# A change to a kernel

A Trainium2 kernel in raw Bass. Each change is traced through the code before it is run; then its result is given, and at the end why.

## The inputs

From the reference program:

~~~python
D_MODEL = 2048
BATCH = 1
SEQ = 256
DEPTH = 2
GRID_W = 64
CTX_LEN = 256
N_EVEN = (DEPTH + 1) // 2
N_ODD = DEPTH // 2
POOL_WINDOWS = (2, 4, 8, 16)
N_POOL = 4
POOL_W = D_MODEL // 2
POOL_GROUP = POOL_W // N_POOL
RWKV_W = D_MODEL // 2
RWKV_HEAD = 64
RWKV_HEADS = RWKV_W // RWKV_HEAD
LORA_W = 64
GN_EPS = 64e-5
ATT_HEADS = 16
HEAD_DIM = D_MODEL // ATT_HEADS
KV_HEADS = 4
GROUP = ATT_HEADS // KV_HEADS
ATT_W = ATT_HEADS * HEAD_DIM
KV_W = KV_HEADS * HEAD_DIM
AXIS_DIM = HEAD_DIM // 2
ROPE_THETA = 10000.0
Q_BLOCK = 128
EV_GATE_W = POOL_W + RWKV_W
EV_IN = POOL_W + 3 * RWKV_W + 4 * LORA_W + EV_GATE_W
EV_SPLITS = (POOL_W, POOL_W + RWKV_W, POOL_W + 2 * RWKV_W, POOL_W + 3 * RWKV_W,
             POOL_W + 3 * RWKV_W + 2 * LORA_W, POOL_W + 3 * RWKV_W + 4 * LORA_W)
OD_IN = ATT_W + 2 * KV_W + ATT_W
DEEPNORM_ALPHA = (2 * DEPTH) ** 0.25
DEEPNORM_BETA = (8 * DEPTH) ** -0.25
DEPTH_2 = 1
N_MEM = 256
D_MIX = D_MODEL
GROUP_W = D_MIX // 4
GLA_HEADS = 4
def setup_inputs(seed=0):
    out = dict(first_inputs(seed))
    for name, value in second_inputs(seed + 1).items():
        if name != "x":
            out[name + "_2"] = value
    return out
def setup_inputs(seed=0):
    import zlib
    import numpy as np
    out = dict(_drawn_inputs(seed))
    spreads = {}
    factors = {'c_ctx': 2.729,
     'mod_b': 8.0,
     'pool_scale': 8.0,
     'rw_mu_lora': 4.712,
     'rw_w2': 8.0,
     'rw_a0': 8.0,
     'rw_k_k': 8.0,
     'rw_k_a': 7.379,
     'rw_gn_g': 8.0,
     'rw_gn_b': 8.0,
     'q_norm_g': 8.0,
     'k_norm_g': 8.0,
     'gla_gk_b_2': 5.535,
     'gla_norm_g_2': 8.0,
     'hy_ffn_b1_2': 8.0,
     'hy_ffn_b2_2': 7.44,
     'hy_sin_freq_2': 8.0,
     'grp_norm_g_2': 4.238,
     'mem_norm_g_2': 8.0,
     'final_norm_g_2': 2.741}
    for name, (base, spread) in spreads.items():
        noise = np.random.default_rng([zlib.crc32(name.encode()), seed]).standard_normal(out[name].shape)
        drawn = base * np.exp(spread * noise) if base else spread * noise
        out[name] = __import__('jax').numpy.asarray(drawn.astype(out[name].dtype))
    for name, factor in factors.items():
        out[name] = (out[name] * factor).astype(out[name].dtype)
    return out
~~~

## The kernel

This version passes the check below. Parts that the changes do not touch are left out, as marked.

~~~python
from contextlib import ExitStack
import numpy as np
import concourse.bass as bass
from concourse import mybir
F32 = mybir.dt.float32
F32R = mybir.dt.float32r
ALU = mybir.AluOpType
ACT = mybir.ActivationFunctionType
AXX = mybir.AxisListType.X
P = 128
D = 2048
KT = D // P
# ... lines 13 to 21 left out
CHORES = (1, 3)
# ... lines 23 to 36 left out
    at, cols, off = {}, [], 0
# ... lines 38 to 41 left out
        at[name] = (off, a.shape[1])
# ... lines 43 to 85 left out
def constants_mix():
# ... lines 87 to 111 left out
    feats = np.concatenate([tt[:, None], np.cos(fa), -np.sin(fa)], 1)
    mask = np.ones((T, 1))
    mask[0] = 0.0
    return _pack([
# ... lines 116 to 119 left out
        ("feats", feats.T),
# ... lines 121 to 132 left out
for _n, _, _w in VECS:
# ... lines 134 to 139 left out
def lay_vectors(x):
    cols = [np.asarray(x[key], np.float32).reshape(-1, P).T for _, key, _ in VECS]
# ... lines 142 to 151 left out
LAT, CTX = 0, 1
# ... lines 153 to 162 left out
        self.ap, self.at, self.end = ap, base, end
    def take(self, n):
        a, self.at = self.at, self.at + n
# ... lines 166 to 172 left out
    def at(self, *name):
        return self.named.get(name) or self.unknown(name)
# ... lines 175 to 180 left out
class Eng:
    def __init__(self, e, table, sem):
        self.e, self.table, self.sem, self.had, self.tail = e, table, sem, {}, None
    def on(self, sem):
        self.sem = sem
    def n(self, *names, sem=None, by=1):
        s = sem or self.sem
        c = self.table.counts[s] = self.table.counts.get(s, 0) + by
        for name in names:
            self.table.named[name] = (s, c)
        if sem is None:
            self.tail = (s, c)
        return self.table.sems.get(s), by
    def here(self, *name):
        self.table.named[name] = self.tail
    def last(self):
        return self.tail
    def wait_ge(self, sem, count):
        if self.e is not None and self.had.get(sem, 0) < count:
            self.had[sem] = count
            self.e.wait_ge(self.table.sems[sem], count)
# ... lines 202 to 239 left out
        self.slot, self.use, self.base, self.m, self.n, self.after = slot, use, base, m, n, after
        self.name = (slot, use)
class Group:
    def __init__(self, act_, kt, tiles, w, c0, n, kind, args, done, is_feats, rot):
        self.act, self.kt, self.tiles, self.w, self.c0, self.n = act_, kt, tiles, w, c0, n
        self.kind, self.args, self.done, self.feats, self.rot = kind, args, done, is_feats, rot
# ... lines 246 to 248 left out
        self.c0, self.kind, self.args, self.bank = c0, kind, args, None
# ... lines 250 to 253 left out
class Unit:
    def __init__(self, group, k, m, half, last_half):
        self.group, self.k, self.m, self.half, self.last_half = group, k, m, half, last_half
# ... lines 257 to 269 left out
class Lane:
    def __init__(self, take):
        t = take
        self.r, self.v, self.kp, self.t1 = (t(256) for _ in range(4))
# ... lines 274 to 307 left out
    def cols(self, k, tl=None):
# ... lines 309 to 314 left out
    def cols(self, k, tl=None):
        c = slice(0, self.raw[k].shape[1]) if tl is None else slice(tl * P, tl * P + P)
        return self.hi[k][:, c], self.lo[k][:, c]
def layout(nc, ctx, I, out):
    M = Memory()
    M.I, M.out = I, out
    def sb(name, n):
        return ctx.enter_context(nc.sbuf_tensor(name, [P, n], F32))
# ... lines 323 to 326 left out
    M.bank = [ctx.enter_context(nc.psum_tensor(f"bank{i}", [P, 512], F32))[:] for i in range(2)]
    lanes = [ctx.enter_context(nc.psum_tensor(f"lane{i}", [P, 1536], F32))[:] for i in range(2)]
    M.bank += [a[:, 512 * i:512 * i + 512] for a in lanes for i in range(3)]
    M.pair = [a[:, 0:1024].rearrange("p (b n) -> p b n", b=2) for a in lanes]
    M.cm = sb("cm", cm_np.shape[1])[:]
    M.vec = sb("vec", NVEC)[:]
    M.vx = sb("vx", 16)[:]
    M.smod = sb("smod", KT * 32)[:]
    M.smv = M.smod.rearrange("p (k s) -> p k s", s=32)
    M.mrows = sb("mrows", 512)[:]
    M.modv = sb("modv", 192)[:]
    M.omu = sb("omu", 48)[:]
    M.gnb = sb("gnb", 8)[:]
    M.small = sb("small", 64)[:]
    M.st2 = sb("st2", 64)[:]
    M.ring = sb("ring", RING * PIECE)[:]
# ... lines 343 to 347 left out
    def R(ap):
        key = ap.offset, ap.shape[1]
        if key not in views:
            views[key] = nc.alloc_sbuf_tensor_at(f"r{key[0]}_{key[1]}", [P, key[1]], F32R, offset=arena_at + 4 * key[0])
        return views[key][:]
    at = lambda o, n: arena[:, o:o + n]
# ... lines 354 to 357 left out
    M.R, M.at = R, at
# ... lines 359 to 361 left out
    M.C = C
    M.ident, M.nh = C("ident"), C("neghalf")
    M.SI = [M.cm[:, cm_at[f"sc{d}"][0]:cm_at[f"sc{d}"][0] + 128] for d in range(2)]
    M.vcol = lambda name, i: M.vec[:, VEC_AT[name][0] + i:VEC_AT[name][0] + i + 1]
    M.v0 = lambda n, w: M.vec[:, VEC_AT[n][0]:VEC_AT[n][0] + w]
    M.w0h, M.a0h, M.omka, M.ps_h = M.small[:, 0:16], M.small[:, 16:32], M.small[:, 32:40], M.small[:, 48:56]
    M.mv = [M.modv[:, 96 * l:96 * l + 96].rearrange("p (f s) -> p f s", s=2) for l in range(2)]
    M.mb = [M.vec[:, VEC_AT["mod_b"][0] + 48 * l:VEC_AT["mod_b"][0] + 48 * l + 48] for l in range(2)]
# ... lines 370 to 372 left out
    M.modcol = modcol
    sp = Space(arena, 0, free_words)
    M.h0 = Pair("h0", sp.take(KT * SEQ2), sp.take(KT * SEQ2), KT, R)
    M.hT = M.h0.x
    mark_mix = KT * SEQ2 + 8 * SEQ2
    M.mix_r = at(KT * SEQ2, 8 * SEQ2).rearrange("p (k t) -> p k t", k=8)
    M.lora = [sp.take(256).rearrange("p (j n) -> p j n", j=2) for _ in range(2)]
    lraw = sp.take(2 * 516)
    M.tw, M.ta = sp.take(512), sp.take(512)
    seg2 = lambda ap: ap.rearrange("p (s t) -> p s t", s=2)
    M.wd_p, M.ad_p = seg2(lraw[:, 0:516]), seg2(lraw[:, 516:1032])
    M.rkv = [[seg2(sp.take(516)) for _ in range(3)] for _ in range(2)]
    M.sg = [sp.take(512) for _ in range(2)]
    M.o_d = [lraw[:, 0:512], lraw[:, 512:1024]]
    M.lane = [Lane(sp.take), Lane(sp.take)]
    M.stage = [sp.take(512) for _ in range(2)]
    M.spill = nc.dram_tensor("spill", [16, P, 512], F32, kind="Internal").ap()
    M.spill_mix = nc.dram_tensor("spill_mix", [8, P, 512], F32, kind="Internal").ap()
    assert sp.at <= XR, (sp.at, XR)
    M.parts = [(R(at(XR + i * PIECE, PIECE // 2)), R(at(XR + i * PIECE + PIECE // 2, PIECE // 2))) for i in range(3)]
    sp.at = mark_mix
    M.mix_p = sp.take(8 * SEQ2).rearrange("p (k t) -> p k t", k=8)
    M.x_tm = sp.take(4 * D).rearrange("p (t n) -> p t n", t=4)
    mark_pool = sp.at
    M.cpool = sp.take(cp_np.shape[1])
    M.cnt = [M.cpool[:, cp_at[f"cnt{g}"][0]:cp_at[f"cnt{g}"][0] + T].unsqueeze(1).to_broadcast([P, 2, T]) for g in range(4)]
    M.poolw = sp.take(2048).rearrange("p (g k n) -> p g k n", g=4, k=2)
    lo_at = [mark_mix + k * SEQ2 if k < 8 else KT * SEQ2 + (k - 8) * SEQ2 for k in range(KT)]
    M.mix = Tiles("mix", [at(lo_at[k], SEQ2) for k in range(KT)], [at(k * SEQ2, SEQ2) for k in range(KT)], R)
    PADW = 272
    M.edges = sp.take(24 * PADW).rearrange("p (s t) -> p s t", s=24)
    M.apad = [M.edges[:, 2 * i:2 * i + 2, :] for i in range(8)]
    M.sums = [[M.edges[:, 16 + 4 * j + 2 * i:18 + 4 * j + 2 * i, :] for i in range(2)] for j in range(2)]
    M.sgp = at(0, 8 * 512).rearrange("p (f t) -> p f t", f=8)
    assert sp.at + 2048 <= XR
    M.pooled = [[seg2(sp.take(512)) for _ in range(2)] for _ in range(2)]
    sp = Space(arena, mark_pool, XR)
    M.lng, M.lnb = sp.take(D), sp.take(D)
    M.dtmp = sp.take(512)
    lnst = sp.take(128)
    sp.at = XK + 2 * D + 3 * 2048
    M.gbc = [sp.take(D) for _ in range(2)]
    M.lnq = [lnst[:, 32 * tl:32 * tl + 32] for tl in range(4)]
    half_of = lambda side: lambda o: at(o + T * (1 - side), T)
    lat, ctx_ = half_of(LAT), half_of(CTX)
    M.h1l = Tiles("h1l", [lat(o) for o in lo_at], [lat(k * SEQ2) for k in range(KT)], R)
    M.h1c = Tiles("h1c", [ctx_(o) for o in lo_at], [ctx_(k * SEQ2) for k in range(KT)], R)
    M.xk = M.x_tm[:, 2:4, :]
    sp = Space(arena, XK + 2 * D, XR)
    M.ksb = sp.take(4 * 512).rearrange("p (t n) -> p t n", t=4)
    M.vsb = sp.take(4 * 512).rearrange("p (t n) -> p t n", t=4)
    M.kT = sp.take(4 * 512).rearrange("p (h t) -> p h t", h=4)
    qsb_ = sp.take(2 * D)
    M.qsb = qsb_.rearrange("p (t n) -> p t n", t=2)
    M.rtmp = [sp.take(512) for _ in range(3)]
    M.crope = sp.take(cr_np.shape[1])
    M.rope = lambda nm, tl, x: M.crope[:, cr_at[nm][0] + tl * 64 + 32 * x:cr_at[nm][0] + tl * 64 + 32 * x + 32] \
        .unsqueeze(1).to_broadcast([P, 4, 32])
    M.qg, M.kg = sp.take(P), sp.take(P)
    M.st1 = sp.take(64)
    M.gtmp = [sp.take(T) for _ in range(2)]
    M.gF = Tiles("gF", [ctx_(o) for o in lo_at], [qsb_[:, k * T:k * T + T] for k in range(KT)], R)
    M.qT = at(0, 2 * 4096).rearrange("p (h s t) -> p h s t", h=16, s=2)[:, :, 0, :]
    M.pS = [at(16384 + 512 * i, 512) for i in range(4)]
    M.pT = [at(16384 + 2048 + 1024 * i, 1024).rearrange("p (k q) -> p k q", k=4) for i in range(2)]
    M.gb1 = at(XK + 2 * D, D)
    M.lng1, M.lnb1 = at(XK + 3 * D, D), at(XK + 4 * D, D)
    M.hF = Pair("hF", at(0, 4096), at(4096, 4096), KT, R)
    rtm_ = at(RT, 4096)
    M.rtm = rtm_.rearrange("p (t n) -> p t n", t=2)
    sp = Space(arena, M3, XR)
# ... lines 444 to 447 left out
    M.X_ = X_
    M.xcol = lambda name, tl: cx[:, cx_at[name][0] + tl:cx_at[name][0] + tl + 1]
    mark3 = sp.at
    M.mF = Pair("mF", at(MF, 4096), at(0, 4096), KT, R)
    gp = Space(arena, GAP, GAP + 4096)
    M.qk = gp.take(4 * T).rearrange("p (f t) -> p f t", f=4)
    M.vg = gp.take(2 * 1024).rearrange("p (t n) -> p t n", t=2)
    M.oacc = gp.take(2 * 512).rearrange("p (t n) -> p t n", t=2)
    M.lr = [sp.take(T) for _ in range(2)]
    M.gkw = [sp.take(T) for _ in range(2)]
    M.lrr = sp.take(64).rearrange("p (t n) -> p t n", t=2)
    M.glg = sp.take(P)
    M.gk, M.gab, M.gbc_ = sp.take(T), sp.take(T), sp.take(T)
    M.gx = sp.take(4 * T)
    M.gx4 = [M.gx[:, T * i:T * i + T] for i in range(4)]
    M.sts = M.gx.rearrange("p (c n) -> p c n", c=8)
    M.qe, M.kd = sp.take(T), sp.take(T)
    M.scm = sp.take(512).rearrange("p (x t) -> p x t", x=4)
    M.gdc = sp.take(8)
    M.uf = sp.take(4 * T).rearrange("p (g t) -> p g t", g=4)
    M.zq_, M.kz_, M.kdz_ = sp.take(2 * T), sp.take(2 * T), sp.take(512)
    M.zq = M.zq_.rearrange("p (h t) -> p h t", h=2)
    M.kz = M.kz_.rearrange("p (h t) -> p h t", h=2)
# ... lines 471 to 518 left out
    M.pairs = {"mix": M.mix, "h1l": M.h1l, "h1c": M.h1c, "gF": M.gF, "hF0": M.hF, "hF16": M.hF, "hF32": M.hF, "mF": M.mF,
               "mT": M.mT, "oF": M.oF, "ff": M.ff}
    M.diag = {"dtmp": M.dtmp, "rtmp1": M.rtmp[1]}
    M.gate = {"gbc0": M.gbc[0], "gbc1": M.gbc[1], "gb1": M.gb1}
# ... lines 523 to 534 left out
def order_of_work():
    order = []
    def step(*s):
        order.append(s)
    fillings = [0] * NBANK
    def bank(turn):
        b = turn.next()
        fillings[b] += 1
        return b, fillings[b] - 1
# ... lines 544 to 558 left out
    def drain(gen):
        for _ in gen:
# ... lines 561 to 706 left out
                    break
                hp, sm, pc, h = ready_.pop(0)
                split_.append((hp, blocks(pc, 1024 * h, h == 1, [(sm, 8 * h + k) for k in range(8)])))
            if not split_:
                if not big_sums:
                    return
                yield False
                continue
            hp, u = split_.pop(0)
            for end in ev_blocks(u, ev_turn):
                if end and hp is not None and u.blocks[0][0].kind == "gate_in":
                    made[0] = hp
                yield end
    sources = [products(), modulations()]
    share = [0.0, 0.0]
    def fill(n):
        share[0] += n
        while share[0] >= 1 and sources:
            share[0] -= 1
            share[1] += MOD_SHARE
            i = 0
            if share[1] >= 1:
                share[1] -= 1
                i = len(sources) - 1
            end = next(sources[i], None)
            if end is None:
                sources.pop(i)
            if end:
                return
    def lane(d):
        for hp in range(HPS):
            while made[0] < hp:
                fill(1)
            for seg in range(2):
                for i, w in enumerate(unit(d, hp, seg)):
                    if i == 4 and d == 1 and seg == 0 and hp:
                        step("spill_mix", hp - 1)
                    yield w
            if d == 1:
                if hp == HPS - 1:
                    assert not sources
                step("combine", hp)
                combined[0] = hp
    def rows(act_, kt, tiles, w, c0, n, kind, args=(), done=None, rot=0):
        return Group(act_, kt, tiles, w, c0, n, kind, args, done, False, rot)
    def feats(act_, kt, w, c0, kind, args=(), done=None):
        return Group(act_, kt, [0, 1, 2, 3], w, c0, 512, kind, args, done, True, 0)
    chores = []
    def finish_chores():
        while chores:
            drain(chores.pop(0))
    waiting, ahead = [], [0]
    def stream(groups, turn, first=(0, 0)):
        stretches = [(g, k0, i >= first[0] or k0 >= first[1]) for i, g in enumerate(groups)
                     for k0 in range(0, g.kt, 2 * min(g.kt, PIECE // 2 // g.n))]
        count = 0
        for g, k0, _ in sorted(stretches, key=lambda s: s[2]):
            g.turn = turn
            hk = min(g.kt, PIECE // 2 // g.n)
            m2 = min(2 * hk, g.kt - k0)
            for h in range(0, m2, hk):
                u = Unit(g, k0 + h, min(hk, m2 - h), h, h + hk >= m2)
                u.whole = (k0, m2)
                waiting.append(u)
                count += 1
        def run():
            for _ in range(count):
                prime(min(3, len(waiting)))
# ... lines 775 to 781 stand in the diff
        return run()
    at_hand = [None]
    def load_ahead(n):
        for u in waiting[:n]:
            g = u.group
            if u.half == 0 and u.piece is None:
                u.piece = piece(g.w, None, (u.whole[0] + g.rot) % g.kt, u.whole[1], g.c0, g.n)
    def prepare(u):
        load_ahead(ahead[0] + 1)
        if u.half == 0:
            at_hand[0] = u.piece
        u.piece = at_hand[0]
        u.number, u.part = numbers[0], numbers[0] % 3
        numbers[0] += 1
        step("split_w", u)
    def prime(n):
        while ahead[0] < n:
            prepare(waiting[ahead[0]])
            ahead[0] += 1
    def unit_products(u):
        g = u.group
        if u.k == 0:
            g.banks = [bank(g.turn) for _ in g.tiles]
        step("times_w", u)
        if u.k + u.m == g.kt:
            for b, f in zip(g.banks, g.tiles):
                step(g.kind, b, f, *g.args)
# ... lines 809 to 818 stand in the diff
    out_lat = stream(out_groups([2, 3], [1]) + out_groups([2, 3, 0, 1], [0]) + out_groups([2, 3], [2, 3]), out_turn, (2, 8))
    out_ctx = stream(out_groups([0, 1], [1, 2, 3]), out_turn)
    TAIL = {"centre": (8, 9), "gn_sum": (10, 11)}
    lanes = [lane(0), lane(1)]
    rounds, begun, ended = 0, False, False
    while lanes[0] or lanes[1]:
        for d in range(2):
            if lanes[d] is None or (d == 1 and rounds < LAG):
                continue
            x = next(lanes[d], None)
            if x is None:
                lanes[d] = None
            elif d == 0 or lanes[0] is None:
                fill_after = FILL.get(x, 0)
        fill(fill_after)
        rounds += 1
        if len(sources) == 1 and not begun:
            begun = True
            slot_turn.items, slot_turn.n = [2, 0, 1], 0
            load_ahead(1)
        if not sources and not ended:
            ended = True
            step("ev_done")
            load_ahead(6)
            prime(1)
        if ended and x in TAIL:
            for k in TAIL[x]:
                step("split", "mix", k)
            if x == "gn_sum":
                next(out_lat)
    step("mark", "first")
    for k in range(12, KT):
        step("split", "mix", k)
    next(out_lat)
# ... lines 853 to 865 stand in the diff
    step("load_ln0")
    step("rope_load")
    for side_, name in ((LAT, "gbc1"), (CTX, "gbc0")):
        chores.append(gate_rows(0, side_, name, "dtmp", out_aux))
    def norm_turned(name, tls, turn):
        step("norm0", tls)
        yield
        for q in range(4):
            step("norm0_q", tls, q)
            yield
            for ft in (4 * q, 4 * q + 2):
                step("h1", name, ft, bank(turn))
                yield
    drain(out_lat)
    step("lat_done")
    weave(norm_turned("h1l", [2, 3], out_aux), out_ctx, 1.7)
    def head_norm(what, tl, i):
        step("hn_square", what, tl, i)
        yield 1
        step("hn_scale", what, tl, i)
        yield 1
        step("hn_gain", what, tl, i)
        if what == "q" or tl >= 2:
            for x in range(2):
                step("hn_turn", what, tl, i, x)
                yield 1
                step("hn_turned", what, tl, i, x)
        step("hn_done", what, tl, i)
    def k_done():
        step("k_rows")
        for tl in range(4):
            chores.append(head_norm("k", tl, 0))
    def q_transposed(n):
        for h in range(4 * n, 4 * n + 4, 2):
            step("q_turned", n, h, bank(aux))
        ready.add(n)
    def v_done():
        finish_chores()
        step("v_rows")
        for h in range(4):
            step("k_turned", h, bank(aux))
        q_transposed(0)
        q_transposed(1)
    def later(f, *args):
        f(*args)
        yield 1
    def q_done(n):
        def f():
            step("q_rows", n)
            if n == 3:
                chores.append(later(q_transposed, 2))
            for tl in range(2):
                chores.append(head_norm("q", tl, n))
        return f
    ready = set()
    def attend(n):
        for h in range(4 * n, 4 * n + 4):
            for qt in range(2):
                step("scores", n, h, qt, bank(aux))
            yield ATT[0]
            for kt2 in range(2):
                step("p_turned", h, kt2, bank(aux))
            yield ATT[1]
            step("values", n, h, bank(aux))
            yield ATT[2]
    q_group = lambda n: rows("h1l", KT, [0, 1], "od_w_in", n * 512, 512, "to_q", (n,), q_done(n))
    g_group = lambda n, done=None: feats("h1l", KT, "od_w_in", OD_G + 512 * n, "gate_heads", (n,), done)
    fill = stream([q_group(0), q_group(1),
                   rows("h1a", KT, [0, 1, 2, 3], "od_w_in", OD_K, 512, "to_k", (), k_done),
                   rows("h1a", KT, [0, 1, 2, 3], "od_w_in", OD_V, 512, "to_v", (), v_done),
                   q_group(2), q_group(3),
                   g_group(0, lambda: chores.append(later(q_transposed, 3))),
                   g_group(1, lambda: chores.append(gate_rows(1, LAT, "gb1", "rtmp1", aux))),
# ... lines 939 to 951 left out
    to_gla = stream([rows("hF0", KT, [0, 1], "w_in_2", W2_LR, 32, "lr_in", (), lambda: step("lr_turned", bank(aux))),
                     feats("hF0", KT, "w_in_2", 0, "qk_in")]
# ... lines 954 to 966 left out
    fill = stream([feats("hF0", KT, "w_in_2", W2_S + 512 * n, "us_in", (n,)) for n in range(3)]
                  + [feats("hF0", KT, "w_in_2", W2_F, "uf_in")], st_turn)
# ... lines 969 to 993 left out
    to_hyena = stream([feats("hF0", KT, "w_in_2", W2_H + 512 * n, "uh_in", (n,)) for n in range(3)], st_turn)
# ... lines 995 to 1027 left out
    def splits(n):
        for _ in range(n):
            step("split", "mF", early.pop(0))
    def hyena():
# ... lines 1032 to 1050 left out
        for m, side_ in (("hc", 0), ("hb", 1), ("hd", 0)):
            for o in range(2):
                for f in range(2):
                    step("hy_filter", m, side_, o, f, bank(hy_turn))
# ... lines 1055 to 1075 left out
    for k in range(8, 12):
        step("split", "mF", k)
    weave(normed("mT", "memr", "mem_g", aux, ("mem",)), fill, 2)
    kv = stream([feats("mT", KT, "w_xkv_2", 512 * n, "kf_in", (n,)) for n in range(4)]
# ... lines 1080 to 1100 left out
    fill = stream([feats("hF16", KT, "w_xq_2", 512 * n, "xq_in", (n,), q_ready(n)) for n in range(4)]
                  + [rows("oF", KT, [0, 1], "w_xo_2", n * 512, 512, "add_x", ("x4", n, 0)) for n in range(4)], st_turn)
    drain(kv)
    step("kv_done")
    for h in range(4):
        while h not in asked:
            next(fill)
        if h < 3:
            weave(cross(h), fill, 1)
        else:
            drain(cross(h))
    groups = []
    for n in range(FT // 4):
        groups += [feats("hF32", KT, "w_gate_up_2", 512 * n, "ff_gate", (n,)),
                   feats("hF32", KT, "w_gate_up_2", DFF + 512 * n, "ff_up", (n,))]
    groups[-1].done = lambda: step("load_fg")
    groups += [rows("ff", FT, [0, 1], "w_down_2", n * 512, 512, "add_x", ("x5", n, 1)) for n in range(4)]
    feed_forward = stream(groups, Turn(list(range(8))))
    drain(fill)
    step("x4_done")
    drain(normed("hF32", "xk", 32, turn_all, ("x4",), summed=True))
    step("ff_go")
    drain(feed_forward)
    for tl in range(2):
        step("finish", tl)
    return order
def sync_program(sp, M, order):
    I = M.I
    def fence(name):
        for e in ENGINES:
            sp.wait_ge(*sp.table.at("fence", name, e))
    def load(name, o, a):
        sp.dma(o, a).then_inc(*sp.n((name,), sem=f"ld_{name}", by=16))
    def start():
        load("cm", M.cm, I["k_main"])
        load("vec", M.vec, I["k_vec"])
    def load_piece(pc, w, l, k0, c0):
        if pc.after:
            sp.wait_ge(*sp.table.at(*pc.after))
        src = I[w][l] if l is not None else I[w]
        src = src[0] if len(src.shape) == 3 else src
        dst = M.ring[:, pc.base:pc.base + pc.m * pc.n].rearrange("p (k n) -> p k n", k=pc.m)
        sp.dma(dst, w_src(src, k0, pc.m, c0, pc.n)).then_inc(*sp.n(("loaded", *pc.name), sem=f"ring_{pc.slot}", by=16))
    def load_xT(q):
        load(f"xT{q}", M.hT[:, 4 * q:4 * q + 4, :], I["k_xT"][:, 4 * q:4 * q + 4, :])
    def load_blocks(pc, k0, m, cols):
        if pc.after:
            sp.wait_ge(*sp.table.at(*pc.after))
        for i, c0 in enumerate(cols):
            dst = M.ring[:, pc.base + i * m * P:pc.base + (i + 1) * m * P].rearrange("p (k n) -> p k n", k=m)
            sp.dma(dst, w_src(I["ev_w_in"], k0, m, c0, P)).then_inc(*sp.n(("loaded", *pc.name), sem=f"ring_{pc.slot}", by=16))
    def spill_mix(hp):
        sp.wait_ge(*sp.table.at("mixr", hp))
        sp.dma(M.spill_mix[hp], M.sg[hp % 2]).then_inc(*sp.n(("mix_out", hp), sem=f"mix_out{hp % 2}", by=16))
    def ev_done():
        sp.wait_ge(*sp.table.at("ev_done"))
        for hp in range(HPS - 1):
            sp.wait_ge(*sp.table.at("mix_out", hp))
            load(f"mixb{hp}", M.mix_r[:, hp, :], M.spill_mix[hp])
    def load_lora(hp):
        if hp >= 2:
            for e in ENGINES:
                sp.wait_ge(*sp.table.at("rkv_free", hp - 2, e))
        for j, nm in enumerate(("rw_w2", "rw_a2")):
            sp.dma(M.lora[hp % 2][:, j, :], I[nm][:, hp * P:hp * P + P]) \
                .then_inc(*sp.n(("lora", hp), sem=f"ld_lora{hp % 2}", by=16))
    def load_pool():
        fence("first")
# ... lines 1169 to 1179 stand in the diff
        load("xl", M.x_tm[:, 2:4, :], I["x"][0].rearrange("(t p) n -> p t n", p=P))
    def load_ln0():
        fence("pool")
        load("ln0g", M.lng, row(I["ln_g"][0]))
        load("ln0b", M.lnb, row(I["ln_b"][0]))
    def rope_load():
        fence("pool")
        load("crope", M.crope, I["k_rope"])
        load("qg", M.qg, row(I["q_norm_g"][0]))
        load("kg", M.kg, row(I["k_norm_g"][0]))
    def load_ln1():
        fence("att")
        load("ln1g", M.lng1, row(I["ln_g"][1]))
        load("ln1b", M.lnb1, row(I["ln_b"][1]))
    def load_mix():
        fence("block2")
        load("cx", M.cx, I["k_mix"])
        for d in range(2):
            load(f"gkw{d}", M.gkw[d][0:16, :], I["gla_gk_w_2"][0, d])
        load("glg", M.glg, row(I["gla_norm_g_2"][0]))
    def hy_load():
        fence("hyena")
        load("hw1", M.w1[0:33, :], I["hy_ffn_w1_2"][0])
        load("hw2", M.w2[0:64, :], I["hy_ffn_w2_2"][0])
        for i in range(2):
            load(f"hw3{i}", M.w3s[i][0:64, :], I["hy_ffn_w3_2"][0][:, 1024 * i:1024 * i + 1024])
        load("dec", M.dec, row(I["hy_decay_2"].rearrange("a b c d -> (a b c d)")))
    def load_skip():
        fence("conv")
        load("skip", M.skip, row(I["hy_skip_2"].rearrange("a b c -> (a b c)")))
    def load_mem():
        load("mem", M.memx, I["mem_2"][0].rearrange("(t p) n -> p t n", p=P))
    def load_fg():
        sp.wait_ge(*sp.table.at("gate_up_read"))
        load("fg", M.fg, row(I["final_norm_g_2"]))
    def finish(tl):
        for h in range(2):
            sp.wait_ge(*sp.table.at("result", tl, h))
            c = slice(1024 * h, 1024 * h + 1024)
            sp.dma(M.out[0, tl * P:tl * P + P, c], M.xk[:, tl, c]).then_inc(*sp.n(("stored",), sem="stored", by=16))
        if tl == 1:
            sp.wait_ge(*sp.table.at("stored"))
    take = {f.__name__: f for f in (start, load_piece, load_xT, load_blocks, spill_mix, ev_done, load_lora, load_pool, pool_done, load_ln0, rope_load,
                                    load_ln1, load_mix, hy_load, load_skip, load_mem, load_fg, finish)}
    for s in order:
        if s[0] in take:
            take[s[0]](*s[1:])
def tensor_program(pe, M, order):
    at, C, ident = pe.table.at, M.C, M.ident
    def fresh(b):
        if b[1]:
            pe.wait_ge(*at("free", b[0], b[1] - 1))
    def mark(name):
        pe.here("fence", name, "pe")
    def fence(name):
        pe.here("fence", name, "pe")
        for e in ENGINES:
            pe.wait_ge(*at("fence", name, e))
    def ring(pc):
        return M.ring[:, pc.base:pc.base + pc.m * pc.n].rearrange("p (k n) -> p k n", k=pc.m)
    def turn4(b, tiles, *waits):
        fresh(b)
        for w in waits:
            pe.wait_ge(*at(*w))
        for j, a in enumerate(tiles):
            i = pe.tr(M.bank[b[0]][:, j * P:j * P + P], a, ident)
        i.then_inc(*pe.n(("full", *b)))
    def start():
# ... lines 1248 to 1310 left out
    tiles = [(c, x, y) for c in range(2) for x in range(2) for y in range(2)]
# ... lines 1312 to 1314 left out
    def P_LR(d, n, bp):
# ... lines 1316 to 1320 left out
        for c, h, q in tiles:
# ... lines 1322 to 1324 left out
        for c, h, q in tiles:
# ... lines 1326 to 1368 left out
    def KV(d, n, b):
# ... lines 1370 to 1373 left out
        for c, h, q in tiles:
# ... lines 1375 to 1380 left out
    def solve(d, n, b):
# ... lines 1382 to 1386 left out
        for c, h, q in tiles:
# ... lines 1388 to 1425 left out
    def GH(d, n, bs):
# ... lines 1427 to 1430 left out
        for c, q, h in tiles:
            pe.mm(M.bank[bs[q][0]][half(h), c * 64:c * 64 + 64], s.X[half(q), c, h, 0:64], s.BD[half(q), c, h, :], True, True)
        own_state(s, d, 0, bs).then_inc(*pe.n(("full", *bs[0]), ("full", *bs[1])))
    def state(d, n, i, by, bs):
        s, seg = M.lane[d], n % 2
        x = 3 - i if d else i
        Sc = s.S[(seg + i) % 2]
        pe.wait_ge(*at("S", d, n, i))
        pe.wait_ge(*at("G", d, n))
        pe.wait_ge(*at("Q", d, n))
        t = slice(x * 64, x * 64 + 64)
        if not (seg == 1 and i == 3):
            if i < 3 - seg:
                own_state(s, d, i + 1, bs)
            for h in range(2):
                o = M.bank[bs[x % 2][0]][half(h), P + x // 2 * 64:P + x // 2 * 64 + 64]
                m = pe.mm(o, s.G[half(h), t], Sc[half(h), :], False, True)
            m.then_inc(*pe.n(("S_mm", d, n, i)))
        for h in range(2):
            m = pe.mm(M.bank[by[0]][half(h), 256 + x * 64:256 + x * 64 + 64], Sc[half(h), :], s.Q[half(h), t], False, i == 3)
        m.then_inc(*pe.n(("y_mm", d, n, i)))
    def centre(d, n, by, b):
        s = M.lane[d]
        fresh(b)
        pe.wait_ge(*at("y", d, n))
        pe.mm(M.bank[b[0]][:, 0:256], C("cen_bd"), s.y, True, True)
        pe.wait_ge(*at("rk", d, n))
        pe.mm(M.bank[b[0]][:, 256:512], C("ones_bd"), s.t1, True, True).then_inc(*pe.n(("full", *b)))
    def gn_sum(d, n, b, b2):
        pe.wait_ge(*at("gn_sq", d, n))
        head_sums(b2, M.lane[d].ysq, C("head_mean"), "gn_sum", d, n)
    def read_out(d, n, b, b2):
        pe.wait_ge(*at("gn_rs", d, n))
        spread(M.lane[d], b2)
        pe.here("unit_end", d, n, "pe")
    def combine(hp):
        pe.here("rkv_free", hp, "pe")
    def first_done():
        pe.on("pe_rest")
    def times_w(u):
        g = u.group
        hi, lo = (a[:, 0:u.m * g.n].rearrange("p (k n) -> p k n", k=u.m) for a in M.parts[u.part])
        if u.k == 0:
            for b in g.banks:
                fresh(b)
        pe.wait_ge(*at("w", u.number))
        end = u.k + u.m == g.kt
        for j in range(u.m):
            k = u.k + j
            for b, f in zip(g.banks, g.tiles):
                pair, tl = (("h1c", f) if f < 2 else ("h1l", f - 2)) if g.act == "h1a" else (g.act, f)
                kk = (k + g.rot) % g.kt
                pe.wait_ge(*at(pair, kk))
                if g.feats:
                    c = slice(f * P, f * P + P)
                    r_hi, r_lo = M.pairs[pair].cols(kk)
                    l_hi, l_lo = hi[:, j, c], lo[:, j, c]
                    o = M.bank[b[0]][:, 0:T]
                else:
                    l_hi, l_lo = M.pairs[pair].cols(kk, tl)
                    r_hi, r_lo = hi[:, j, :], lo[:, j, :]
                    o = M.bank[b[0]][:, 0:g.n]
                pe.mm(o, l_hi, r_hi, k == 0, False)
                pe.mm(o, l_hi, r_lo, False, False)
                i = pe.mm(o, l_lo, r_hi, False, k == g.kt - 1)
                if j == u.m - 1 and (end or f == g.tiles[-1]):
                    names = [("full", *b)] if end else []
# ... lines 1498 to 1504 stand in the diff
            o = pe.mm(M.bank[b[0]], M.poolw[:, g, k, i * P:i * P + P], M.pooled[g % 2][k].rearrange("p s t -> p (s t)"),
                      k == 0, k == 1)
        o.then_inc(*pe.n(("full", *b), ("pool_read", g, i)))
    def pool_done():
        pe.here("fence", "pool", "pe")
    def gate_row(l, side_, name, tmp, q, b):
        fresh(b)
        pe.wait_ge(*at("gate_diag", l, side_, q))
        t = M.diag[tmp]
        for j in range(4):
            i = pe.mm(M.bank[b[0]][:, j * P:j * P + P], C("ones"), t[:, j * P:j * P + P], True, True)
        i.then_inc(*pe.n(("full", *b), ("diag_read", l, side_, q)))
    def lat_done():
        pe.here("mix_read", LAT)
    def ctx_done():
        pe.here("mix_read", CTX)
    def h1(name, ft, b):
        t0 = 2 if name == "h1l" else 0
        pe_tiles = [M.x_tm[:, t0 + tl, (ft + j) * P:(ft + j + 1) * P] for j in range(2) for tl in range(2)]
        turn4(b, pe_tiles, (f"ln0_{t0}", ft // 4, 0), (f"ln0_{t0}", ft // 4, 1))
    def h1_done():
        pe.here("h1", "pe")
    def v_rows():
        pe.here("h1c_read")
    def k_turned(h, b):
        turn4(b, [M.ksb[:, tl, h * P:h * P + P] for tl in range(4)], ("hn", "k", 3, 0))
    def q_turned(n, h, b):
        turn4(b, [M.qsb[:, tl, (h + j) * P:(h + j + 1) * P] for j in range(2) for tl in range(2)], ("hn", "q", 1, n))
        pe.here("q_read", n)
    def scores(n, h, qt, b):
        fresh(b)
        pe.wait_ge(*at("qT", n))
        pe.wait_ge(*at("kT", 3))
        pe.mm(M.bank[b[0]], M.qT[:, h, qt * P:qt * P + P], M.kT[:, n, :], True, True).then_inc(*pe.n(("full", *b)))
    def p_turned(h, kt2, b):
        turn4(b, [M.pS[(2 * h + qt) % 4][:, k * P:k * P + P] for k in (2 * kt2, 2 * kt2 + 1) for qt in range(2)],
              ("pS", h, 0), ("pS", h, 1))
        pe.here("pS_read", h)
    def values(n, h, b):
        fresh(b)
        pe.wait_ge(*at("pT", h, 1))
        pe.wait_ge(*at("v_rows", "dve"))
        pe.wait_ge(*at("v_rows", "act"))
        for k in range(4):
            i = pe.mm(M.bank[b[0]][:, 0:T], M.vsb[:, k, n * P:n * P + P], M.pT[h % 2][:, k, :], k == 0, k == 3)
        i.then_inc(*pe.n(("full", *b), ("pT_read", h)))
    def attended():
        pe.here("fence", "att", "pe")
    def rms(dst, src, tl, after, summed):
        pe.here("at_rms", dst, tl)
    def rms_turned(dst, ft, gain, b, after):
        turn4(b, [M.rtm[:, tl, (ft + j) * P:(ft + j + 1) * P] for j in range(2) for tl in range(2)],
              ("rn", dst, 0, ft // 4), ("rn", dst, 1, ft // 4))
    def lr_turned(b):
        fresh(b)
        pe.wait_ge(*at("lrr", 1))
        for d in range(2):
            for tl in range(2):
                i = pe.tr(M.bank[b[0]][0:16, (2 * d + tl) * P:(2 * d + tl + 1) * P], M.lrr[:, tl, 16 * d:16 * d + 16], ident)
        i.then_inc(*pe.n(("full", *b)))
    def gla_ready():
        pe.here("rtm_read")
    def gl_gate(d, hp, i, b):
        pe.here("gl", i, "pe")
        fresh(b)
        pe.wait_ge(*at(f"gkw{d}"))
        pe.wait_ge(*at("lr"))
# ... lines 1572 to 1638 left out
    def hy_one(b):
# ... lines 1640 to 1642 left out
        pe.mm(M.bank[b[0]][0:64, 0:T], M.w1[0:33, :], M.X_("feats", rows=33), True, True).then_inc(*pe.n(("full", *b)))
# ... lines 1644 to 1655 left out
    def hy_filter(m, side_, o, f, b):
        fresh(b)
        pe.wait_ge(*at("hy_side", o, 1))
        for k in range(2):
            i = pe.mm(M.bank[b[0]], M.X_(m, k)[:, f * P:f * P + P], M.fb(k, o)[side_], k == 0, k == 1)
# ... lines 1661 to 1707 left out
    take = {f.__name__: f for f in (
        start, mod, mod_col, ev_times, shift, kk_sum, keys, turn_AV, P_LR, KR, double, KV,
        turn_BK, solve, QY, GH, state, centre, gn_sum, read_out,
        combine, first_done, times_w, pool_mix, pool_done, gate_row, lat_done, ctx_done, h1, h1_done, v_rows, k_turned, q_turned,
# ... lines 1712 to 1717 left out
def vector_program(v, M, order):
    at = v.table.at
# ... lines 1720 to 1753 left out
    def h0(q):
        v.wait_ge(*at(f"xT{q}"))
        own()
        for ft in range(4 * q, 4 * q + 4):
            h = M.hT[:, ft, T:2 * T]
            v.ts(h, h, M.modcol(0, SCALE, ft, LAT), M.modcol(0, SHIFT, ft, LAT), MUL, ADD).then_inc(*v.n(("h0_lat", ft)))
# ... lines 1760 to 1780 left out
    def gate_in(hp, b):
        v.wait_ge(*at("gate_tanh", hp))
        g = M.sg[hp % 2]
        v.stt(g, g, 1.0, M.bank[b[0]], ADD, MUL).then_inc(*v.n(("free", *b), ("sg", hp)))
# ... lines 1785 to 1910 left out
    def combine(hp):
# ... lines 1912 to 1915 left out
        dst = M.sg[hp % 2]
# ... lines 1917 to 1919 left out
        v.stt(dst, M.o_d[0], 0.5, M.sg[hp % 2], MUL, MUL).then_inc(*v.n(("mixr", hp)))
        v.here("rkv_free", hp, "dve")
        own()
    def first_done():
        for e in ENGINES:
            v.wait_ge(*at("fence", "first", e))
        for i in range(16):
            v.wait_ge(*at("spilled", i))
        v.on("dve_rest")
        v.ts(M.ps_h, M.v0("pool_scale", 8), 0.5, None, MUL).then_inc(*v.n(("ps_h",)))
    def split_w(u):
        hi, lo = (a[:, 0:u.m * u.group.n].rearrange("p (k n) -> p k n", k=u.m) for a in M.parts[u.part])
        pc = u.piece
        src = M.ring[:, pc.base:pc.base + pc.m * pc.n].rearrange("p (k n) -> p k n", k=pc.m)[:, u.half:u.half + u.m, :]
        v.wait_ge(*at("w_hi", u.number))
        v.tt(lo, src, hi, SUB).then_inc(*v.n(("w", u.number), *([("emptied", *pc.name)] if u.last_half else [])))
    def split(name, k):
        p = M.pairs[name]
        v.wait_ge(*at("hi", name, k))
        v.tt(p.lo[k], p.raw[k], p.hi[k], SUB).then_inc(*v.n((name, k)))
    def pool_chain(e, ft):
        w = POOL_WINDOWS[ft // 2]
        u, (sa, sb) = M.apad[ft], M.sums[ft % 2]
        e.tt(sa[:, :, 1:272], u[:, :, 0:271], u[:, :, 1:272], ADD).then_inc(*e.n())
        src, dst, reach, n = sa, sb, 1, 2
        while n < w:
            at0, to0 = (8, 264) if n * 2 == w else (4, 268)
            e.wait_ge(*e.last())
            e.tt(dst[:, :, at0:to0], src[:, :, at0 - reach:to0 - reach], src[:, :, at0 + reach:to0 + reach], ADD) \
                .then_inc(*e.n())
            src, dst = dst, src
            reach *= 2
            n *= 2
        return src, u
    def pool(ft):
        g = ft // 2
        if ft % 2 == 0:
            v.wait_ge(*at(f"u{ft}"))
            v.wait_ge(*at("pads0"))
            own()
            src, u = pool_chain(v, ft)
            own()
            v.wait_ge(*at("cpool"))
            if g >= 2:
                v.wait_ge(*at("pool_read", g - 2, 1))
            pm = M.pooled[g % 2][0]
            v.tt(pm, src[:, :, 8:264], M.cnt[g], MUL).then_inc(*v.n())
            own()
            v.tt(pm, pm, u[:, :, 8:264], SUB).then_inc(*v.n(("pooled", ft)))
        v.wait_ge(*at("pool_tanh", ft))
        v.stt(M.sgp[:, ft, :], M.mix_p[:, ft, :], 1.0, M.sgp[:, ft, :], ADD, MUL).then_inc(*v.n(("pool_gate", ft)))
    def pool_mix(g, i, b):
        ft = 2 * g + i
        full(b)
        v.wait_ge(*at("ps_h"))
        v.wait_ge(*at("pool_gate", ft))
        v.stt(M.mix_p[:, ft, :], M.bank[b[0]], M.ps_h[:, ft:ft + 1], M.sgp[:, ft, :], MUL, MUL) \
            .then_inc(*v.n(("free", *b), ("mixp", ft)))
    def pool_done():
        v.here("fence", "pool", "dve")
    def gate_diag(l, side_, name, tmp, q):
        if l == 0 and q == 0:
            for e in ENGINES:
                v.wait_ge(*at("fence", "pool", e))
        if q:
            v.wait_ge(*at("diag_read", l, side_, q - 1))
        elif side_ == CTX:
            v.wait_ge(*at("diag_read", l, LAT, 3))
        v.wait_ge(*at("mod", l, 11))
        t = M.diag[tmp]
        for j in range(4):
            v.ts(t[:, j * P:j * P + P], M.ident, M.modcol(l, GATE, 4 * q + j, side_), None, MUL) \
                .then_inc(*v.n(("gate_diag", l, side_, q)))
    def residual(xs, b, gate, stats, n):
        v.tt(M.bank[b[0]], M.bank[b[0]], gate[:, n * 512:n * 512 + 512], MUL).then_inc(*v.n())
        own()
        v.stt(xs, xs, ALPHA, M.bank[b[0]], MUL, ADD).then_inc(*v.n(("free", *b)))
        own()
        v.bn_stats(stats[:, 6 * n:6 * n + 6], xs).then_inc(*v.n())
    def add_first(b, tl, n):
        full(b)
        v.wait_ge(*at("gate", 0, LAT if tl >= 2 else CTX, 3))
        v.wait_ge(*at("xc"))
        v.wait_ge(*at("xl"))
        residual(M.x_tm[:, tl, n * 512:n * 512 + 512], b, M.gbc[tl // 2], M.lnq[tl], n)
    def norm_roots(key, sts):
        for i, st in enumerate(sts):
            own()
            v.bn_aggr(st[:, 24:26], st[:, 0:24]).then_inc(*v.n())
            own()
            root(st[:, 26:27], st[:, 25:26], 1.0, RMS_EPS, "ln_in", key, i)
            v.wait_ge(*at("ln_pow", key, i))
            v.stt(st[:, 27:28], st[:, 24:25], -1.0, st[:, 26:27], MUL, MUL).then_inc(*v.n(("ln_st", key, i)))
    def norm_gain(key, q, i, xt, g, b):
        c = slice(q * 512, q * 512 + 512)
        v.wait_ge(*at("ln_x", key, q, i))
        v.tt(xt[:, c], xt[:, c], g[:, c], MUL).then_inc(*v.n())
        own()
        v.tt(xt[:, c], xt[:, c], b[:, c], ADD).then_inc(*v.n((key, q, i)))
    def ctx_done():
        v.here("ctx_added")
    def norm0(tls):
        v.wait_ge(*at("ln0g"))
        v.wait_ge(*at("ln0b"))
        norm_roots(f"ln0_{tls[0]}", [M.lnq[tl] for tl in tls])
    def norm0_q(tls, q):
        norm_gain(f"ln0_{tls[0]}", q, 0, M.x_tm[:, tls[0], :], M.lng, M.lnb)
    def h1(name, ft, b):
        p, side = M.pairs[name], LAT if name == "h1l" else CTX
        full(b)
        v.wait_ge(*at("mix_read", side))
        v.wait_ge(*at("mod", 1, 7))
        v.wait_ge(*at("h1_even", name, ft))
        v.ts(p.raw[ft + 1], M.bank[b[0]][:, T:2 * T], M.modcol(1, SCALE, ft + 1, side), M.modcol(1, SHIFT, ft + 1, side),
             MUL, ADD).then_inc(*v.n(("free", *b), ("h1_odd", name, ft)))
        split(name, ft)
        split(name, ft + 1)
    def h1_done():
        v.here("h1", "dve")
    def copied(b, dst, *names):
        full(b)
        v.cp(dst, M.bank[b[0]][:, 0:dst.shape[-1]]).then_inc(*v.n(("free", *b), *names))
    def behind_h1():
        for e in ENGINES:
            v.wait_ge(*at("h1", e))
    def to_q(b, tl, n):
        if tl % 2:
            copied(b, M.qsb[:, tl, n * 512:n * 512 + 512])
    def to_k(b, tl):
        if tl % 2:
            behind_h1()
            copied(b, M.ksb[:, tl, :])
    def to_v(b, tl):
        if tl % 2:
            behind_h1()
            copied(b, M.vsb[:, tl, :])
    def k_rows():
        v.here("k_rows", "dve")
    def v_rows():
        v.here("v_rows", "dve")
    def q_rows(n):
        v.here("q_rows", n, "dve")
    def hn_square(what, tl, i):
        st = M.hn_stat(what, tl)
        v.wait_ge(*at("hn_sq", what, tl, i))
        root(st, st, 1.0 / P, RMS_EPS, "hn_in", what, tl, i)
    def hn_gain(what, tl, i):
        buf, gain = M.hn_rows(what, tl, i), M.kg if what == "k" else M.qg
        for nm in ("crope", "qg", "kg"):
            v.wait_ge(*at(nm))
        v.wait_ge(*at("hn_scaled", what, tl, i))
        v.tt(h4(buf), h4(buf), gain.unsqueeze(1).to_broadcast([P, 4, P]), MUL).then_inc(*v.n(("hn_g", what, tl, i)))
    def hn_turn(what, tl, i, x):
# ... lines 2073 to 2101 left out
    def gate_heads(b, f, n):
        tmp, h = M.gtmp[f % 2], 4 * n + f
        v.wait_ge(*at("gh_tanh", h))
        v.stt(tmp, tmp, 1.0, M.bank[b[0]][:, 0:T], ADD, MUL).then_inc(*v.n(("free", *b)))
        own()
        v.wait_ge(*at("att", h))
        v.stt(M.gF.raw[h], M.gF.raw[h], 0.5, tmp, MUL, MUL).then_inc(*v.n(("gated", h)))
        split("gF", h)
    def add_second(b, tl, n):
        full(b)
        v.wait_ge(*at("gate", 1, LAT, 3))
# ... lines 2113 to 2331 left out
    def hy_filter(m, side_, o, f, b):
# ... lines 2333 to 2409 left out
    def ff_up(b, f, n):
# ... lines 2411 to 2414 left out
        split("ff", c)
# ... lines 2416 to 2427 left out
    take = {f.__name__: f for f in (
        start, mod_col, h0, ev_split, lora_shift, gate_in, shift, kk_sum, keys, P_LR, KR, double, solve, QY, GH, state, centre,
        read_out, combine, first_done, split_w, split, pool, pool_mix, pool_done, gate_diag, add_first, ctx_done,
# ... lines 2431 to 2438 left out
def scalar_program(a, M, order):
    at = a.table.at
# ... lines 2441 to 2462 left out
    def h0(q):
# ... lines 2464 to 2466 left out
        for ft in range(4 * q, 4 * q + 4):
            h = M.hT[:, ft, 0:T]
            a.act(h, h, ACT.Identity, scale=M.modcol(0, SCALE, ft, CTX), bias=M.modcol(0, SHIFT, ft, CTX)).then_inc(*a.n())
# ... lines 2470 to 2495 left out
    def gate_in(hp, b):
# ... lines 2497 to 2499 left out
        a.act(M.sg[hp % 2], M.bank[b[0]], ACT.Tanh, scale=0.5).then_inc(*a.n(("gate_tanh", hp)))
# ... lines 2501 to 2576 left out
    def spill_out(i, b):
        st = M.stage[i % 2]
        if i >= 2:
            a.wait_ge(*at("spilled", i - 2))
        copied(b, st)
        own()
        a.dma(M.spill[i], st).then_inc(*a.n(("spilled", i), sem=f"spill{i}", by=16))
    def first_done():
        for e in ENGINES:
            a.wait_ge(*at("fence", "first", e))
        for i in range(16):
            a.wait_ge(*at("spilled", i))
        a.on("act_rest")
    def split_w(u):
        hi = M.parts[u.part][0][:, 0:u.m * u.group.n].rearrange("p (k n) -> p k n", k=u.m)
# ... lines 2592 to 2597 left out
    def split(name, k, *waits):
# ... lines 2599 to 2602 left out
    def split_step(name, k):
        if name == "mix":
            split(name, k, ("mixp", k) if k < 8 else ("mixr", 7) if k == KT - 1 else (f"mixb{k - 8}",))
        else:
            own()
            split(name, k, ("fence", "hyena", "pe"), ("sc_out",))
    def pool(ft):
        a.wait_ge(*at(f"sg{ft}"))
        a.act(M.mix_p[:, ft, :], M.sgp[:, ft, :], ACT.Tanh, scale=0.5).then_inc(*a.n(("pool_tanh", ft)))
    def pool_done():
        a.here("fence", "pool", "act")
    def gate_row(l, side_, name, tmp, q, b):
# ... lines 2615 to 2617 left out
        copied(b, M.gate[name][:, q * 512:q * 512 + 512], ("gate", l, side_, q))
# ... lines 2619 to 2625 left out
    def h1(name, ft, b):
        p, side = M.pairs[name], LAT if name == "h1l" else CTX
# ... lines 2628 to 2633 left out
        split(name, ft)
        split(name, ft + 1, ("h1_odd", name, ft))
# ... lines 2636 to 2700 left out
    def gate_heads(b, f, n):
# ... lines 2702 to 2706 left out
        split("gF", h, ("gated", h), ("q_read", 2 if n == 0 else 3))
# ... lines 2708 to 2831 left out
    def hy_filter(m, side_, o, f, b):
# ... lines 2833 to 2891 left out
    def ff_up(b, f, n):
        c = 4 * n + f
        split("ff", c, ("ff_u", c))
# ... lines 2895 to 2901 left out
    take["split"] = split_step
# ... lines 2903 to 2905 left out
def pool_program(g, M, order):
    at = g.table.at
# ... lines 2908 to 2952 left out
    def first_done():
        for e in ENGINES:
            g.wait_ge(*at("fence", "first", e))
        for i in range(16):
            g.wait_ge(*at("spilled", i))
# ... lines 2958 to 2960 left out
    def pool(ft):
        if ft % 2:
# ... lines 2963 to 2978 left out
            g.wait_ge(*at("cpool"))
# ... lines 2980 to 3067 left out
def program(nc, I, out):
    with ExitStack() as ctx:
        M = layout(nc, ctx, I, out)
        order = order_of_work()
        table = Table()
        engines = ((sync_program, "sp"), (vector_program, "dve"), (scalar_program, "act"), (pool_program, "pool"),
                   (tensor_program, "pe"))
        for run, name in engines:
            run(Eng(None, table, name), M, order)
        table.again({s: ctx.enter_context(nc.semaphore(f"s_{s}")) for s in table.counts})
        block = ctx.enter_context(nc.Block())
        @block.sync
        def _(e):
            sync_program(Eng(e, table, "sp"), M, order)
        @block.vector
        def _(e):
            vector_program(Eng(e, table, "dve"), M, order)
        @block.scalar
        def _(e):
            scalar_program(Eng(e, table, "act"), M, order)
        @block.gpsimd
        def _(e):
            pool_program(Eng(e, table, "pool"), M, order)
        @block.tensor
        def _(e):
            tensor_program(Eng(e, table, "pe"), M, order)
_WEIGHTS = ["x", "ctx", "mod_w", "ln_g", "ln_b", "ev_w_in", "ev_w_out", "pool_w", "rw_w2", "rw_a2", "od_w_in", "od_w_out",
# ... lines 3095 to 3097 left out
def kernel(**inputs):
# ... lines 3099 to 3105 left out
    host["k_pool"] = constants_pool()[0]
# ... lines 3107 to 3119 left out
~~~

## The check

Each version is built for the chip and then run in the instruction-level simulator with its race detector on. The run must end, and the outputs must be finite and agree with the reference within bounds. A version can fail by a data race, a semaphore race, a deadlock, NaN or inf, wrong values, a read of memory that it has not written, or a refusal by the build. The simulator fills memory that was never written with NaN and refuses most reads of bytes that still belong to an earlier tile.

## Change 1, to the kernel above

~~~diff
--- before.py
+++ after.py
@@ -775,7 +775,7 @@
                 u = waiting.pop(0)
                 ahead[0] -= 1
                 unit_products(u)
-                for _ in range(CHORES[len(u.group.tiles) == 4 and not u.group.feats or u.group.act == "mix"]):
+                for _ in range(CHORES[u.group.act == "h1a"]):
                     if chores and next(chores[0], 0) == 0:
                         chores.pop(0)
                 yield 1
@@ -809,10 +809,12 @@
             if g.done:
                 g.done()
     def gate_rows(l, side_, name, tmp, turn):
+        step("gate_diag", l, side_, name, tmp, 0)
         for q in range(4):
-            step("gate_diag", l, side_, name, tmp, q)
             yield 1
             step("gate_row", l, side_, name, tmp, q, bank(turn))
+            if q < 3:
+                step("gate_diag", l, side_, name, tmp, q + 1)
     out_turn, out_aux = Turn([0, 1, 3, 2, 4, 5]), Turn([6, 7])
     def out_groups(tiles, ns):
         return [rows("mix", KT, tiles, "ev_w_out", n * 512, 512, "add_first", (n,), None, 8) for n in ns]
@@ -853,13 +855,15 @@
     step("first_done")
     step("load_pool")
     def pool_work():
-        for ft in range(8):
-            step("pool", ft)
-            if ft % 2:
-                yield (2, 2, 2, 1)[ft // 2]
+        for g in range(5):
+            if g < 4:
+                step("pool", 2 * g)
+                step("pool", 2 * g + 1)
+                yield (2, 1, 2, 2)[g]
+            if g:
                 for i in range(2):
-                    step("pool_mix", ft // 2, i, bank(out_aux))
-                    step("split", "mix", ft - 1 + i)
+                    step("pool_mix", g - 1, i, bank(out_aux))
+                    step("split", "mix", 2 * g - 2 + i)
     weave(pool_work(), out_lat)
     load_ahead(6)
     step("pool_done")
@@ -1169,11 +1173,13 @@
         for f in range(8):
             sp.wait_ge(*sp.table.at("spilled", 2 * f))
             load(f"u{f}", M.apad[f][:, :, 8:264], M.spill[2 * f].rearrange("p (s t) -> p s t", s=2))
-        load("cpool", M.cpool, I["k_pool"])
-        load("poolw", M.poolw, I["pool_w"][0].rearrange("g (k p) n -> p g k n", p=P))
-        for f in range(8):
-            sp.wait_ge(*sp.table.at("spilled", 2 * f + 1))
-            load(f"sg{f}", M.sgp[:, f, :], M.spill[2 * f + 1])
+            if f == 1:
+                load("cpool", M.cpool, I["k_pool"])
+            if f % 2:
+                load(f"poolw{f // 2}", M.poolw[:, f // 2], I["pool_w"][0, f // 2].rearrange("(k p) n -> p k n", p=P))
+                for i in (f - 1, f):
+                    sp.wait_ge(*sp.table.at("spilled", 2 * i + 1))
+                    load(f"sg{i}", M.sgp[:, i, :], M.spill[2 * i + 1])
     def pool_done():
         fence("first")
         load("xc", M.x_tm[:, 0:2, :], I["ctx"][0].rearrange("(t p) n -> p t n", p=P))
@@ -1498,7 +1504,7 @@
                     i.then_inc(*pe.n(*names, *([("used", u.number)] if f == g.tiles[-1] else [])))
     def pool_mix(g, i, b):
         fresh(b)
-        pe.wait_ge(*at("poolw"))
+        pe.wait_ge(*at(f"poolw{g}"))
         for ft in (2 * g, 2 * g + 1):
             pe.wait_ge(*at("pooled", ft))
         for k in range(2):
~~~

### Trace

1. The hunks in order.
 - Hunk 1: the index into `CHORES = (1, 3)` becomes `u.group.act == "h1a"`. This sets how many chore advances follow each unit, and so the order of `gate_diag` and `gate_row` steps against the `times_w` and `add_first` steps.
 - Hunk 2: `gate_rows` emits `gate_diag` q=0 before the loop and q+1 after each `gate_row`. It touches `M.dtmp` and `M.rtmp[1]`, the banks of `out_aux` (6 and 7) and of `aux`, and the names `gate_diag`, `diag_read`, `gate`.
 - Hunk 3: `pool_work` becomes a five-trip loop in which `pool_mix` of g-1 follows `pool` of g. Yields are (2, 1, 2, 2). It touches `M.pooled`, `M.sgp`, `M.mix_p`, banks 6 and 7, and mix tiles 0 to 7.
 - Hunk 4: `load_pool` interleaves its loads, and `poolw` becomes `poolw0` to `poolw3` with semaphores `ld_poolw0` to `ld_poolw3`.
 - Hunk 5: PE `pool_mix` waits `poolw{g}`.

2. Hunks 4 and 5, names and coverage. Odd f is 1, 3, 5, 7, so `f // 2` is 0, 1, 2, 3, and `(f - 1, f)` covers 0 to 7. Every `sg{i}` and every `poolw{g}` is loaded exactly once. `M.poolw[:, f // 2]` is [128, 2, 256]; the source `(k p) n -> p k n` gives [128, 2, 256] from one 256 by 256 matrix. Those are the same bytes as before, with one dim fewer. Each load has its own semaphore, which fits the Trainium skill's DMA page: only the full 16 says that the data landed, and one semaphore belongs to each load in flight. The wait on `spilled` before each `sg` load is kept, and `fence("first")` still precedes every load. `cpool` now goes out after u1; its readers still wait `cpool`. Closed.

3. Hunk 3, unrolled: pool 0, 1, yield 2; pool 2, 3, yield 1, mix 0, splits 0 and 1; pool 4, 5, yield 2, mix 1, splits 2 and 3; pool 6, 7, yield 2, mix 2, splits 4 and 5; mix 3, splits 6 and 7.
 Does group 2 overwrite a `pooled` buffer still being read? On VectorE, `pool(4)` waits `at("pool_read", 0, 1)`, which is incremented by `pool_mix` 0, earlier in the order; `pool(6)` likewise waits for `pool_mix` 1. The odd tiles' wait on GpSimd is in omitted lines. ScalarE runs tanh 2 and 3 before split 0, so VectorE's `pool(2)` wait on `pool_tanh` does not depend on a later step. Split k overwrites `sgp[k]` (mix hi, at k*512) only after `mixp` k, which is the last read of it. This closes for the printed lines.

4. The units of `out_lat`, needed for the yields. `PIECE` is in omitted lines. `blocks(pc, 1024 * h, ...)` puts 8 tiles of 128 columns in each half of a piece, so a piece is at least 2048 words. With 2048, `hk = 1024 // 512 = 2`, a stretch is 4 k and a group is 8 units. With `first=(2, 8)` the first 8 units are groups 0 and 1 at k 0 to 7 (mix tiles 8 to 15 by `rot` 8). Then come units 8 to 11, group 0 at k 8 to 15 (mix tiles 0 to 7), and units 12 to 15, group 1.
 Two units are consumed by `next(out_lat)` before `pool_work`. The yields total 7 in both versions, so if `weave` (omitted) takes that many, units 2 to 8 run inside it. Unit 8 needs mix tiles 0 and 1.

5. Does unit 8 come too early now? The last yield of 2 runs units 7 and 8 after splits 0 to 3 have been emitted. `pe.wait_ge(*at(pair, kk))` for tiles 0 and 1 therefore refers to earlier steps. A piece of 4096 words would instead make the old second yield reach tiles 0 to 3 before split 2, which contradicts a passing base; 2048 fits. Closed.

6. Hunk 2 on its own. The advances give: diag 0; row 0 and diag 1; row 1 and diag 2; row 2 and diag 3; row 3 and end. The old generator emitted the same sequence: diag 0, then row 0 and diag 1 on the second advance, and so on. `gate_diag` still waits `diag_read` q-1 before rewriting `dtmp`. Five advances complete one side, as before. Closed.

7. Hunk 1, the count. For `act == "mix"` the old index was true, giving `CHORES[1]` = 3. The new index is false, giving `CHORES[0]` = 1. For `h1a` (four tiles, rows) it stays 3.
 Which steps depend on the rate? The LAT and CTX `gate_rows` are appended to `chores` after `pool_work`, and then `drain(out_lat)` runs units 9, 10, 11 and on. Unit 11 reaches k = 16 = `g.kt`, so `unit_products` emits `add_first` for group 0, tiles 2 and 3, before the chores of unit 11 are advanced.

8. Old rate: units 9 and 10 give 6 advances. The fifth emits `gate_row` LAT 3, so the gate is complete before the `add_first` of unit 11.
 New rate: units 9 and 10 give 2 advances, emitting diag 0, row 0 and diag 1 only. Then unit 11 emits `add_first` for tile 2. After it come row 1 and diag 2 (unit 11), row 2 and diag 3 (unit 12), and row 3 (unit 13).

9. Does something let `add_first` go ahead? On VectorE: `v.wait_ge(*at("gate", 0, LAT if tl >= 2 else CTX, 3))`. Names are numbered by a whole first pass with `Eng(None, ...)`, so the lookup finds the final count of `gate` LAT 3 and the wait is a real one. That count comes from ScalarE's copy in `gate_row` q=3, which must have the bank filled. The filling is PE's `gate_row` q=3, which does `pe.wait_ge(*at("gate_diag", l, side_, q))`. `gate_diag` q=3 is incremented by `v.ts(t[...], M.ident, ...)` on VectorE, which sits after the blocked `add_first` in VectorE's own stream. The Trainium skill's PSUM page calls VectorE's queue strict FIFO, and a wait in its stream holds what follows. The cycle is VectorE `add_first` → ScalarE gate copy → PE `gate_row` → VectorE `gate_diag`.

10. Could the omitted `weave` rescue it? It would have to leave at least five units of group 0 and group 1 between the appending of the chores and unit 11, that is, consume four units or fewer for yields that total 7. The yield values, sized to stop just past unit 8, speak against that. A larger piece leaves even fewer units. On the printed lines `finish_chores` is called only in `v_done`, much later.

11. A second place of the same kind: group 1 holds tiles 0 and 1 and ends at unit 15. It needs the CTX gate, which is 10 advances from the start; at rate 1 only 6 have run after unit 14. At the old rate there were 18. This would block too.

12. Weighing. The reordered loads and the software-pipelined pool loop close on printed waits. The chore rate does not: VectorE is put to wait for a gate row whose diagonal it builds only later in its own queue. This holds on every schedule, since it follows from program order. Nothing earlier in the order is wrong on the printed lines. The forecast is a deadlock at the first `add_first`; the remaining doubt is the omitted `weave` and `PIECE`.

Verdict before the run: it deadlocks (chance of passing: 7 in 100).

### Result

The version deadlocked.

~~~text
DeadlockException: Deadlock detected!
simulate(): machine quiescent with 54 timeline(s) still parked — deadlock:
  core 0 I-10461: parked on SemWait { wait: SyncWait { sync_type: semaphore, id: 186, ant_name: Some("s_pe_rest"), wait_mode: sem_ge_imm, wait_value: Some(23), wait_reg: None }, receive_overhead_ns: 8 }
  core 0 I-13804: parked on SemWait { wait: SyncWait { sync_type: semaphore, id: 164, ant_name: Some("s_dve_rest"), wait_mode: sem_ge_imm, wait_value: Some(137), wait_reg: None }, receive_overhead_ns: 35 }
[cut]
~~~

## Trying a fix

Steps 7 to 9 found it. By count, `s_pe_rest` 23 is `gate_row` LAT 2, behind the blocked `add_first`; `s_dve_rest` 137 is the first `ln_in` of `norm0`. The message is cut. `mix` needs three advances again, which also cures step 11.

~~~diff
--- before.py
+++ after.py
@@ -776,5 +776,5 @@
                 ahead[0] -= 1
                 unit_products(u)
-                for _ in range(CHORES[u.group.act == "h1a"]):
+                for _ in range(CHORES[u.group.act in ("h1a", "mix")]):
                     if chores and next(chores[0], 0) == 0:
                         chores.pop(0)
~~~

Units 9 and 10 now give six advances, so the fifth emits `gate_row` LAT 3 before unit 11 emits `add_first`; the CTX rows end with unit 12, before unit 15. `h1a` keeps its three. The order after the pool stage then matches the passing kernel on the printed lines. The deadlock came after the pool stage, but a later fault or a left-out GpSimd wait could still show. That risk is small. Chance of passing: 90 in 100.

The patched version passed the check.

The run confirms the deadlock is gone; the patched version was not run on a chip. The patch cures it by giving up the lower rate for `mix`, so for the printed groups all that hunk 1 changed; the other hunks stay, none tested alone. "needs three advances" is false: two would do on the trace's unit counts, but `CHORES` offers 1 or 3. Reading 23 and 137 rested on the left-out `PIECE`, and 23 on `weave` too.

## Why change 1 failed

Program order in the code decides, with what the Trainium skill's PSUM page says of VectorE's queue: it is strict FIFO, so a wait in it holds the `gate_diag` behind it. In the previous kernel the rate of 3 for `mix` protected the wait in `add_first`. A chip would hang too (not run).

The trace in hindsight. The cause was right; steps 7 to 9 decided it. For the cycle of step 9, step 10 is too strict at "at least five units" and "four units or fewer": the fourth advance emits diagonal 3, and unit 11's own advance then emits row 3, so for that cycle alone four units before unit 11 would suffice, with `weave` consuming five or fewer. Step 11's second place is real, and the patched version mends it as well: the CTX rows are complete at unit 12. Steps 4, 5 and 10, and the unit counts in steps 7, 8 and 11, rested on the omitted `PIECE` and `weave`.

To carry over. When a change slows interleaved helper work, count its advances up to the first consumer, and check that every step the consumer's wait needs from the consumer's own engine stands earlier in that engine's stream, and that no step it needs from another engine stands behind a wait for the consumer. A wait for the whole result where only one quarter is read makes this count stricter.
